# A change to a kernel

A Trainium2 kernel in Tile for eight cores. Each change is traced through the code before it is run; then its result is given, and at the end why.

## The inputs

From the reference program:

~~~python
D_MODEL = 2048
BATCH = 1
SEQ = 256
DEPTH = 1
CHUNK = 64
EPS = 1e-6
HALF_STEP = 0.5
D_FF = 5632
CONV_DIM = 1024
CONV_WIDTH = 31
RET_HEADS = 4
RET_QK_DIM = 256
RET_V_DIM = 512
RET_QK = RET_HEADS * RET_QK_DIM
RET_V = RET_HEADS * RET_V_DIM
ROPE_BASE = 10000.0
N_MOD_LAYER = 9
IN_COLS = 2 * CONV_DIM + 2 * RET_QK + 2 * RET_V + 2 * D_MODEL
kernel_name = "chunk_causal_conv_retention_hybrid"
_drawn_inputs = setup_float32
def setup_float32(seed: int = 0) -> dict:
    key = jax.random.key(0)
    ks = iter(jax.random.split(key, 32))
    L, D = DEPTH, D_MODEL
    def w(shape, fan_in):
        return jax.random.normal(next(ks), shape, jnp.float32) * (fan_in ** -0.5)
    def gain(shape):
        return 1.0 + 0.05 * jax.random.normal(next(ks), shape, jnp.float32)
    def bias(shape):
        return 0.02 * jax.random.normal(next(ks), shape, jnp.float32)
    return {
        "x": jax.random.normal(next(ks), (BATCH, SEQ, D), jnp.float32),
        "c": jax.random.normal(next(ks), (BATCH, D), jnp.float32),
        "ada_w": w((L, D, N_MOD_LAYER * D), D),
        "ada_b": bias((L, N_MOD_LAYER * D)),
        "ffn1_norm": gain((L, D)),
        "ffn1_w1": w((L, D, D_FF), D),
        "ffn1_w3": w((L, D, D_FF), D),
        "ffn1_w2": w((L, D_FF, D), D_FF),
        "mix_norm": gain((L, D)),
        "w_in": w((L, D, IN_COLS), D),
        "conv_dw_w": w((L, CONV_WIDTH, CONV_DIM), CONV_WIDTH),
        "conv_dw_b": bias((L, CONV_DIM)),
        "conv_ln_g": gain((L, CONV_DIM)),
        "conv_ln_b": bias((L, CONV_DIM)),
        "conv_pw_w": w((L, CONV_DIM, D), CONV_DIM),
        "ret_gn_g": gain((L, RET_V)),
        "ret_gn_b": bias((L, RET_V)),
        "ret_w_o": w((L, RET_V, D), RET_V),
        "w_out": w((L, D, D), D),
        "ffn2_norm": gain((L, D)),
        "ffn2_w1": w((L, D, D_FF), D),
        "ffn2_w3": w((L, D, D_FF), D),
        "ffn2_w2": w((L, D_FF, D), D_FF),
        "final_norm": gain((D,)),
        "ada_f_w": w((D, 2 * D), D),
        "ada_f_b": bias((2 * D,)),
    }
def setup_float32(seed=0):
    import zlib
    import numpy as np
    out = dict(_drawn_inputs(seed))
    spreads = {}
    factors = {'ffn1_norm': 2.854,
     'conv_dw_b': 8.0,
     'conv_ln_g': 5.811,
     'conv_ln_b': 34.281,
     'ret_gn_g': 4.753,
     'ret_gn_b': 30.437,
     'ffn2_norm': 3.407}
    for name, (base, spread) in spreads.items():
        noise = np.random.default_rng([zlib.crc32(name.encode()), seed]).standard_normal(out[name].shape)
        drawn = base * np.exp(spread * noise) if base else spread * noise
        out[name] = jnp.asarray(drawn.astype(out[name].dtype))
    for name, factor in factors.items():
        out[name] = (out[name] * factor).astype(out[name].dtype)
    return out
def setup_inputs():
    return {k: jnp.asarray(v).astype(jnp.bfloat16) for k, v in setup_float32(0).items()}
~~~

## The kernel

This version passes the check below. Parts that the changes do not touch are left out, as marked.

~~~python
import contextlib
import ml_dtypes
import numpy as np
import concourse.bass as bass
import concourse.tile as tile
from concourse import mybir
AF = mybir.ActivationFunctionType
OP = mybir.AluOpType
BF = mybir.dt.bfloat16
F32 = mybir.dt.float32
F16 = mybir.dt.float16
RG = [list(range(8))]
AX8 = ("core_a", "core_b", "hbm")
# ... lines 14 to 20 stand in the diff
def input_shard_spec():
    return {
        "x": (None, None, AX8),
        "ffn1_norm": (None, AX8),
        "mix_norm": (None, AX8),
        "ffn2_norm": (None, AX8),
        "final_norm": (AX8,),
        "ffn1_w1": (None, None, AX8),
        "ffn1_w3": (None, None, AX8),
# ... lines 30 to 36 stand in the diff
        "conv_ln_b": (None, AX8),
        "conv_pw_w": (None, None, AX8),
# ... lines 39 to 45 stand in the diff
    inv = 10000.0 ** (-np.arange(0, 256, 2, dtype=np.float64) / 256)
    ang = inv[:, None] * pos[None, :]
    rot = np.concatenate([np.cos(ang), np.sin(ang)], axis=1).astype(np.float32)
# ... lines 49 to 60 left out
class Order:
# ... lines 62 to 65 left out
    def spawn(self, gen):
        self.n += 1
        self.side.append((self.t, self.n, gen))
        self.run()
# ... lines 70 to 79 left out
    def pe(self, cost):
        self.t += cost
        self.run()
    def wait(self, events, key):
        while key not in events:
            self.t = max(self.t, min(e[0] for e in self.side))
            self.run()
def kernel(tc: tile.TileContext, ins: dict, outs: list) -> None:
# ... lines 88 to 93 left out
    V, S, G, T = nc.vector, nc.scalar, nc.gpsimd, nc.tensor
# ... lines 95 to 101 left out
    ):
# ... lines 103 to 107 left out
        def big(name):
            return pmm.tile([128, 512], F32, name=name, tag="mm")
        def small(name, shape=(128, 128), dt=F32):
            t = psm.tile([128, 2048 // mybir.dt.size(dt)], dt, name=name, tag="sm")
            n = 1
            for d in shape[1:]:
                n *= d
            v = t[:, 0:n]
            return v.rearrange("p (a b) -> p a b", a=shape[1]) if len(shape) == 3 else v
        def mm(out, lhsT, rhs, start, stop):
            T.matmul(out, lhsT, rhs, start=start, stop=stop, skip_group_check=True)
        chain = []
        def wload(out, in_):
# ... lines 121 to 144 left out
        def ktiles(ap2, k0, n, step=1):
            return ap2.rearrange("(k p) w -> p k w", p=128)[:, k0 : k0 + (n - 1) * step + 1 : step, :]
        def load_ada(j, name):
            t = wp.tile([128, 16, 256], BF, name=name, tag="ada", bufs=2)
            if j < 9:
                src = ins["ada_w"][0][:, bass.ds(spid * 256 + j * D, 256)]
            else:
                src = ins["ada_f_w"][:, bass.ds(spid * 256 + (j - 9) * D, 256)]
            for k in range(0, 16, 4):
                wload(t[:, k : k + 4, :], ktiles(src, k, 4))
            return t
        def load_ffn13(pre):
            ts = []
            for q in range(4):
                t = wp.tile([128, 4, 2 * FF + 64], BF, name=f"{pre}w13_{q}", tag="wf", bufs=8)
                for k in range(0, 4, 2):
                    k0 = KORD[4 * q + k]
                    wload(t[:, k : k + 2, 0:FF], ktiles(ins[pre + "w1"][0], k0, 2, 2))
                    wload(t[:, k : k + 2, FF + 64 : 2 * FF + 64], ktiles(ins[pre + "w3"][0], k0, 2, 2))
                ts.append(t)
            return ts
        def load_ffn2(pre):
            ts = []
# ... lines 168 to 180 stand in the diff
        rows1 = cp.tile([20, 128], BF, name="rows1")
        eye_f = cp.tile([128, 128], F32, name="eye_f")
        eye_b = cp.tile([128, 128], BF, name="eye_b")
        xin = cp.tile([128, 2, 256], BF, name="xin")
        S.dma_start(out=eye_b[:], in_=eye_d[:])
        S.dma_start(out=xin[:], in_=ins["x"][0].rearrange("(h p) f -> p h f", p=128))
        S.dma_start(out=rowsc[:], in_=ins["c"][0].rearrange("(k p) -> k p", p=128))
        S.dma_start(
            out=rows1[0:18, :],
# ... lines 190 to 197 stand in the diff
        aw_sc2 = load_ada(4, "aw_sc2")
        rot = cp.tile([128, 512], F16, name="rot")
        mask = cp.tile([128, 2, 128], F16, name="mask")
        sel = cp.tile([128, 2, 8], F32, name="sel")
        wi = [wp.tile([128, 4, 1536], BF, name=f"wi{q}", tag="wf", bufs=8) for q in range(4)]
# ... lines 203 to 205 left out
        aw_sh2 = load_ada(3, "aw_sh2")
# ... lines 207 to 210 left out
        wload(mask[:], mask_d[bass.ds(spid * 128, 128), :].rearrange("p (b c) -> p b c", b=2))
        wload(sel[:], sel_d[bass.ds(spid * 128, 128), :].rearrange("p (b c) -> p b c", b=2))
        for g in range(4):
            load_cols(512 + g * 256, spid * 256 + 4096 + g * 2048, 256)
# ... lines 215 to 232 stand in the diff
        rows2 = cp.tile([48, 128], BF, name="rows2")
        vecs = [
            ("mix_norm", ins["mix_norm"][0], 2),
            ("ffn2_norm", ins["ffn2_norm"][0], 2),
            ("final_norm", ins["final_norm"][:], 2),
# ... lines 238 to 243 left out
        col = {}
        at = 0
        for nm, src, n in vecs:
# ... lines 247 to 250 left out
        G.dma_start(out=rows2[at : at + 31, :], in_=ins["conv_dw_w"][0])
# ... lines 252 to 257 left out
        sch = Order()
        done = {}
# ... lines 260 to 263 left out
        def matvec(aw, bias, name):
            ps = small(name + "_ps", (128, 2))
            for t in range(2):
                for k in range(16):
                    mm(ps[:, t : t + 1], aw[:, k, t * 128 : (t + 1) * 128], cact[:, k : k + 1], k == 0, k == 15)
            m = cp.tile([128, 2], F32, name=name)
            V.tensor_tensor(m[:], ps, bias, OP.add)
            sch.t += 0.8
            return m
        def adab(j):
            return vt1[:, 2 * j : 2 * j + 2]
# ... lines 275 to 278 left out
        def half(g, name):
# ... lines 280 to 282 left out
        pool_last, pool_sends = [], []
# ... lines 284 to 290 left out
        def pool_step(ins):
            if pool_last:
                behind(ins, pool_last[-1])
            pool_last.append(ins)
        def sent(lead):
            ready, _, send, _ = nc.cur_bb.bb.instructions[-4:]
            if len(pool_sends) >= lead:
# ... lines 298 to 311 stand in the diff
            sent(3)
        def pow_rstd(ms, name, n=1):
            r = ap.tile([128, 2], F32, name=name, tag="rstd", bufs=4)
            i = G.tensor_tensor(r[:, 0:n], ms, nhalf[:, 0:n], OP.pow)
            pool_step(i.ins)
            return r
        def bcast(out_ps, vec):
            mm(out_ps, vec.to_broadcast([128, 128]), eye_f[:], True, True)
# ... lines 320 to 325 stand in the diff
        for h in range(2):
            ps = small(f"xtp{h}", (128, 2, 128), BF)
            for f in range(2):
                T.transpose(ps[:, f, :], xin[:, h, f * 128 : (f + 1) * 128], eye_b[:])
            V.tensor_copy(xT[h][:], ps)
            sq = f256(f"sq1{h}")
            S.activation(sq[:], xT[h][:], AF.Square)
            sq1.append(sq)
        ps = small("vtc", (128, 16), BF)
        T.transpose(ps, rowsc[:], eye_b[0:16, 0:16])
        cact = cp.tile([128, 16], BF, name="cact")
        S.activation(cact[:], ps, AF.Silu)
        ps = small("ss1", (128, 2))
        for h in range(2):
            for f in range(2):
                mm(ps[:, h : h + 1], sq1[h][:, f, :], ones_f[:], f == 0, f == 1)
# ... lines 342 to 368 stand in the diff
        vt2 = cp.tile([128, 48], F32, name="vt2s")
        dwd = cp.tile([128, 31, 128], BF, name="dwd")
        def prep_vt2():
            ps = small("vt2", (128, 48), BF)
            T.transpose(ps, rows2[:], eye_b[0:48, 0:48])
            V.tensor_copy(vt2[:], ps)
            for w in range(31):
# ... lines 376 to 413 stand in the diff
            bc = small(f"bc_{tag}")
            bcast(bc, r[:, 0:1])
            xn = f256(f"xn_{tag}")
            V.tensor_tensor(xn[:], xs[:], bc.unsqueeze(1).to_broadcast([128, 2, 128]), OP.mult)
            ho = ap.tile([128, 2, 128], BF, name=f"ho_{tag}", tag="ho", bufs=2)
# ... lines 419 to 436 stand in the diff
                        emit(ps[:, q * 128 : (q + 1) * 128], 2 * (4 * b + q) + f)
                        if q < 3:
                            sch.pe(cost / 4)
                    dst = send[:, 4 * b : 4 * b + 4, :]
                    src = ps[:].rearrange("p (a t) -> p a t", a=4)
                    if b == 0:
                        S.copy(dst, src)
                    else:
# ... lines 445 to 456 stand in the diff
            base = 640 if i == 10 else (i % 2) * (FF + 64) + (i // 2) * 128
            return w[n // 4][:, n % 4, base : base + 128]
        def copy_tail(t, k):
            S.copy(t[:, k : k + 2, FF : FF + 64], t[:, k : k + 2, 2 * FF : 2 * FF + 64])
        def ffn_act(u1, u3, dst, p, tag):
            s = ap.tile([128, 256], BF, name=f"s_{tag}", tag="sil", bufs=3)
            sz = 1
            for d in u1.shape[1:]:
                sz *= d
            sv = s[0:p, 0:sz]
            if len(u1.shape) == 3:
                sv = sv.rearrange("p (a b) -> p a b", a=u1.shape[1])
# ... lines 469 to 491 stand in the diff
                ps = big(f"up{tag}_{b}")
# ... lines 493 to 508 stand in the diff
                    for q in range(4):
                        j = 2 * (4 * (b % 2) + q) + b // 2
# ... lines 511 to 533 stand in the diff
                m = matvec(aw, bias, name)
                if gain == "half":
                    m = half(m, name + "h")
                elif gain is not None:
# ... lines 538 to 560 stand in the diff
            ps = small(f"s2_{tag}", (128, 2))
            for q, src in enumerate((data, sq)):
                for f in range(nt):
                    mm(ps[:, q : q + 1], src[:, f, :], ones_f[:], f == 0, f == nt - 1)
            sch.t += 0.3 * nt
# ... lines 566 to 572 stand in the diff
                sm = ap.tile([128, 2, 8], F32, name=f"s2m_{tag}", tag="s2m", bufs=2)
                V.tensor_tensor(sm[:], sa[:].rearrange("p r q -> p q r"), sel[:], OP.mult)
                V.tensor_reduce(tot[:], sm[:], mybir.AxisListType.X, OP.add)
            else:
                V.tensor_reduce(tot[:], sa[:].rearrange("p r q -> p q r"), mybir.AxisListType.X, OP.add)
# ... lines 578 to 594 left out
        def in_abq(h):
            ts = slice(h * 128, (h + 1) * 128)
            pair = [big(f"mx0{h}"), big(f"mxq{h}")]
            for i in range(4):
# ... lines 599 to 606 left out
                if i == 3:
                    t1, t2 = f256(f"t1{h}"), f256(f"t2{h}")
                    u = ps[:, 0:256].rearrange("p (f t) -> p f t", f=2)
                    cosb = rot[:, ts].unsqueeze(1).to_broadcast([128, 2, 128])
                    sinb = rot[:, 256 + h * 128 : 384 + h * 128].unsqueeze(1).to_broadcast([128, 2, 128])
                    V.tensor_tensor(t1[:], u, cosb, OP.mult)
                    V.tensor_tensor(t2[:], u, sinb, OP.mult)
                    qs = ap.tile([128, 2, 128], BF, name=f"qs{h}", tag="qs", bufs=2)
# ... lines 615 to 621 stand in the diff
            cps = big(f"cv{h}")
            for w in range(31):
                mm(cps[:, 0:128], dwd[:, w, :], ybuf[:, h * 128 + w : h * 128 + w + 128], w == 0, w == 30)
            yc, ysq = f256(f"yc{h}", 1), f256(f"ysq{h}", 1)
            db = vt2[:, col["dw_b"] : col["dw_b"] + 1]
            S.activation(yc[:, 0, :], cps[:, 0:128], AF.Identity, bias=db)
            S.activation(ysq[:, 0, :], cps[:, 0:128], AF.Square, bias=db)
            def ln():
# ... lines 630 to 633 left out
                S.activation(
# ... lines 635 to 637 left out
                    bias=vt2[:, col["ln_b"] : col["ln_b"] + 1],
                    scale=vt2[:, col["ln_g"] : col["ln_g"] + 1],
                )
                done[f"ln{h}"] = True
            sch.spawn(ln())
            sch.pe(2.0)
# ... lines 644 to 650 stand in the diff
            ps = big(f"mx2{h}")
            for i in range(2):
                proj(ps[:, i * 128 : (i + 1) * 128], 768 + i * 128, h)
                if i == 1:
                    S.activation(sg[h][:], ps[:, 0:256].rearrange("p (f t) -> p f t", f=2), AF.Silu)
                sch.pe(0.52)
        def gates(h):
            ps = big(f"mx3{h}")
            for i in range(4):
                proj(ps[:, i * 128 : (i + 1) * 128], 1024 + i * 128, h)
                if i == 3:
                    S.activation(tg[h][:], ps[:].rearrange("p (f t) -> p f t", f=4), AF.Tanh, scale=0.5)
                sch.pe(0.52)
# ... lines 664 to 670 stand in the diff
            for n, (mh, kind) in enumerate(blocks):
                for f in range(2):
                    mm(
# ... lines 674 to 702 left out
            for f in range(2):
                V.tensor_scalar(
# ... lines 705 to 707 left out
                    vt2[:, col["gn_b"] + f : col["gn_b"] + f + 1],
                    OP.mult,
                    OP.add,
                )
# ... lines 712 to 724 stand in the diff
                    mm(
                        ps[:, i * 128 : (i + 1) * 128],
                        wpw[:, k, i * 128 : (i + 1) * 128],
                        zall[h][:, k, 0, :],
                        k == 0,
                        k == 7,
                    )
            m = ap.tile([128, 4, 128], F32, name=f"m{h}", tag="m", bufs=1)
            mb = ap.tile([128, 2, 128], BF, name=f"mb{h}", tag="mb", bufs=2)
            V.scalar_tensor_tensor(
                m[:, 0:2], tg[h][:, 0:2], 1.0, ps[:, 0:256].rearrange("p (f t) -> p f t", f=2), OP.add, OP.mult
            )
            sch.pe(1.0)
            for i in range(2):
                o = big(f"yr{h}{i}")[:, 0:128]
                for k in range(16):
                    if k == 8:
                        sch.pe(0.52)
# ... lines 743 to 755 stand in the diff
        sch.wait(done, "n20")
        in_abq(0)
        sch.spawn(delayed(4.5, attend(0)))
        conv(0)
# ... lines 760 to 808 stand in the diff
~~~

## The check

Each version is built for the chip and then run in the instruction-level simulator with its race detector on. The run must end, and the outputs must be finite and agree with the reference within bounds. A version can fail by a data race, a semaphore race, a deadlock, NaN or inf, wrong values, a read of memory that it has not written, or a refusal by the build. The simulator fills memory that was never written with NaN and refuses most reads of bytes that still belong to an earlier tile. Tile gives a tile its slot at its first write; tiles of one tag take their slots in the order in which the code first writes them, while other ready work may be reordered; a deadlock over slots is found when the kernel is built.

## Change 1, to the kernel above

~~~diff
--- before.py
+++ after.py
@@ -14,7 +14,7 @@
 D = 2048
 FF = 704
 EPS = 1e-6
-FLIGHT = 730 * 1024
+FLIGHT = 800 * 1024
 KORD = [0, 2, 4, 6, 8, 10, 12, 14, 1, 3, 5, 7, 9, 11, 13, 15]
 SMALL = 2.3
 BIG = 3.3
@@ -30,7 +30,7 @@
         "ffn1_w2": (None, AX8, None),
         "ffn2_w1": (None, None, AX8),
         "ffn2_w3": (None, None, AX8),
-        "ffn2_w2": (None, AX8, None),
+        "ffn2_w2": (None, None, AX8),
         "conv_dw_w": (None, None, AX8),
         "conv_dw_b": (None, AX8),
         "conv_ln_g": (None, AX8),
@@ -39,7 +39,7 @@
         "ret_gn_g": (None, AX8),
         "ret_gn_b": (None, AX8),
         "ret_w_o": (None, None, AX8),
-        "w_out": (None, AX8, None),
+        "w_out": (None, None, AX8),
     }
 def _tables():
     pos = np.arange(256, dtype=np.float64)
@@ -168,13 +168,23 @@
             for q in range(2):
                 t = wp.tile([128, 3, D], BF, name=f"{pre}w2_{q}", tag="wf", bufs=8)
                 w = ins[pre + "w2"][0]
-                if q == 1:
-                    G.memset(t[64:128, 2, :], 0.0)
                 for k in range(3):
                     p = 64 if q * 3 + k == 5 else 128
                     r = q * 384 + k * 128
                     for c in range(0, D, 1024):
                         wload(t[0:p, k, c : c + 1024], w[r : r + p, c : c + 1024])
+                ts.append(t)
+            return ts
+        def load_w2b():
+            w = ins["ffn2_w2"][0].rearrange("(r q) c -> q r c", r=8)
+            ts = []
+            for q in range(2):
+                t = wp.tile([128, 24, 256], BF, name=f"w2b_{q}", tag="wf", bufs=8)
+                for b in range(3):
+                    at = (3 * q + b) * 128
+                    p = min(128, FF - at)
+                    for r in (0, 4):
+                        wload(t[0:p, 8 * b + r : 8 * b + r + 4, :], w[at : at + p, r : r + 4, :])
                 ts.append(t)
             return ts
         rowsc = cp.tile([16, 128], BF, name="rowsc")
@@ -190,8 +200,8 @@
             in_=ins["ada_b"][0].rearrange("(j q p) -> j q p", j=9, p=128)[:, bass.ds(apid * 2, 2), :],
         )
         S.dma_start(out=rows1[18:20, :], in_=ins["ffn1_norm"][0].rearrange("(k p) -> k p", p=128))
+        aw_sh1 = load_ada(0, "aw_sh1")
         aw_sc1 = load_ada(1, "aw_sc1")
-        aw_sh1 = load_ada(0, "aw_sh1")
         w13 = load_ffn13("ffn1_")
         w2 = load_ffn2("ffn1_")
         aw_g1 = load_ada(2, "aw_g1")
@@ -215,18 +225,17 @@
         aw_g2 = load_ada(5, "aw_g2")
         wpw = wp.tile([128, 8, 256], BF, name="wpw")
         wro = wp.tile([128, 16, 256], BF, name="wro")
-        wout = wp.tile([128, 2, D], BF, name="wout")
+        wout = wp.tile([128, 16, 256], BF, name="wout")
         for k in range(0, 8, 4):
             wload(wpw[:, k : k + 4], ktiles(ins["conv_pw_w"][0], k, 4))
         aw_sc3 = load_ada(7, "aw_sc3")
         for k in range(0, 16, 4):
             wload(wro[:, k : k + 4], ktiles(ins["ret_w_o"][0], k, 4))
-        for k in range(2):
-            for c in range(0, D, 1024):
-                wload(wout[:, k, c : c + 1024], ins["w_out"][0][k * 128 : (k + 1) * 128, c : c + 1024])
+        for k in range(0, 16, 4):
+            wload(wout[:, k : k + 4], ktiles(ins["w_out"][0], k, 4))
         aw_sh3 = load_ada(6, "aw_sh3")
         w13b = load_ffn13("ffn2_")
-        w2b = load_ffn2("ffn2_")
+        w2b = load_w2b()
         aw_g3 = load_ada(8, "aw_g3")
         aw_scf = load_ada(10, "aw_scf")
         aw_shf = load_ada(9, "aw_shf")
@@ -298,14 +307,16 @@
                 behind(ready, pool_sends[-lead])
             pool_step(send)
             pool_sends.append(send)
-        def gather(dst, src, stream, pattern="R p f -> S p R f", lead=2):
-            with tc.collective(replica_groups=RG, shared_outs=[dst], sems=1, stream=stream) as cc:
+        def turn():
+            return f"s{len(pool_sends) % 8}"
+        def gather(dst, src, lead=2):
+            with tc.collective(replica_groups=RG, shared_outs=[dst], sems=1, stream=turn()) as cc:
                 (recv,) = cc.sems
-                inc = cc.remote_dma_broadcast_einops(dst, src, remote_sem=recv, repeat=pattern)
+                inc = cc.remote_dma_broadcast_einops(dst, src, remote_sem=recv, repeat="R p f -> S p R f")
                 cc.wait_inc(recv, inc, acquire=[dst])
             sent(lead)
-        def all_to_all(dst, src, stream):
-            with tc.collective(replica_groups=RG, shared_outs=[dst], sems=1, stream=stream) as cc:
+        def all_to_all(dst, src):
+            with tc.collective(replica_groups=RG, shared_outs=[dst], sems=1, stream=turn()) as cc:
                 (recv,) = cc.sems
                 inc = cc.remote_dma_broadcast_einops(dst, src, remote_sem=recv, rearrange="R p S f -> S p R f")
                 cc.wait_inc(recv, inc, acquire=[dst])
@@ -320,6 +331,8 @@
             sch.t += 0.22
         def f256(name, nt=2):
             return ap.tile([128, nt, 128], F32, name=name, tag="f256" if nt == 2 else "f128", bufs=7 if nt == 2 else 4)
+        def wide(name, h, n=2048):
+            return ap.tile([128, 8 * 258], BF, name=name, tag=f"qk{h}", bufs=1)[:, 0:n]
         V.tensor_copy(eye_f[:], eye_b[:])
         xT = [ap.tile([128, 2, 128], F32, name=f"xT{h}") for h in range(2)]
         sq1 = []
@@ -342,27 +355,27 @@
         ss1 = cp.tile([128, 2], F32, name="ss1b")
         V.tensor_copy(ss1[:], ps)
         ssa1 = cp.tile([128, 8, 2], F32, name="ssa1")
-        gather(ssa1[:], ss1[:], "st0", lead=9)
+        gather(ssa1[:], ss1[:], lead=9)
         ps = small("vt1", (128, 20), BF)
         T.transpose(ps, rows1[:], eye_b[0:20, 0:20])
         vt1 = cp.tile([128, 20], F32, name="vt1s")
         V.tensor_copy(vt1[:], ps)
+        sh1 = matvec(aw_sh1, adab(0), "sh1")
+        sha = cp.tile([128, 8, 2], F32, name="sha")
+        gather(sha[:], sh1[:], lead=9)
         sc1 = matvec(aw_sc1, adab(1), "sc1")
         gs1 = gain_scale(sc1, vt1[:, 18:20], "gs1")
-        raw = [ap.tile([128, 8, 256], BF, name=f"raw{f}", tag=f"qk{f}", bufs=1) for f in range(2)]
+        raw = [wide(f"raw{f}", f).rearrange("p (r t) -> p r t", r=8) for f in range(2)]
         xs1 = ap.tile([128, 2, 2, 128], BF, name="xs1")
         for f in range(2):
             for h in range(2):
                 V.tensor_scalar(xs1[:, f, h, :], xT[h][:, f, :], gs1[:, f : f + 1], None, OP.mult)
-            gather(raw[f][:], xs1[:, f].rearrange("p h t -> p (h t)"), f"h{f}", lead=9)
+            gather(raw[f], xs1[:, f].rearrange("p h t -> p (h t)"), lead=9)
         tot = cp.tile([128, 2], F32, name="tot1")
         V.tensor_reduce(tot[:], ssa1[:].rearrange("p r q -> p q r"), mybir.AxisListType.X, OP.add)
         ms = cp.tile([128, 2], F32, name="ms1")
         V.tensor_scalar(ms[:], tot[:], 1.0 / D, EPS, OP.mult, OP.add)
         r1 = pow_rstd(ms[:], "rstd1", 2)
-        sh1 = matvec(aw_sh1, adab(0), "sh1")
-        sha = cp.tile([128, 8, 2], F32, name="sha")
-        gather(sha[:], sh1[:], "st1", lead=9)
         bc1 = small("bc1", (128, 2, 128))
         for h in range(2):
             bcast(bc1[:, h, :], r1[:, h : h + 1])
@@ -376,38 +389,52 @@
                 G.tensor_scalar(
                     dwd[:, w, :], eye_f[:], vt2[:, col["dw"] + w : col["dw"] + w + 1], 0.5, OP.mult, OP.mult
                 )
-        hT2 = ap.tile([128, 2, 16, 128], BF, name="hT2")
-        def norm_steps(h, gs, sh, tag, got, g):
-            xs, sq = f256(f"xs_{tag}"), f256(f"sq_{tag}")
+        hT2 = ap.tile([128, 2, 8, 258], BF, name="hT2")
+        def hk(h, k):
+            return hT2[:, h, k // 2, (k % 2) * 128 : (k % 2) * 128 + 128]
+        def residual(h, tag, g, got, acc):
+            sq = f256(f"sq_{tag}")
             while g not in mods:
                 yield 0.3
             for f in range(2):
                 x = xT[h][:, f, :]
-                part = ap.tile([128, 128], F32, name=f"rs_{tag}{f}", tag="rs", bufs=2)
-                V.tensor_reduce(part[:], got[:, f].rearrange("p r t -> p t r"), mybir.AxisListType.X, OP.add)
-                V.scalar_tensor_tensor(x, part[:], mods[g][:, f : f + 1], x, OP.mult, OP.add)
+                if got is not None:
+                    part = ap.tile([128, 128], F32, name=f"rs_{tag}{f}", tag="rs", bufs=2)[:]
+                    V.tensor_reduce(part, got[:, f].rearrange("p r t -> p t r"), mybir.AxisListType.X, OP.add)
+                else:
+                    part = acc[:, f * 128 : (f + 1) * 128]
+                V.scalar_tensor_tensor(x, part, mods[g][:, f : f + 1], x, OP.mult, OP.add)
                 S.activation(sq[:, f, :], x, AF.Square)
-                if f == 0:
+                if f == 0 and got is not None:
                     yield 1.2
             yield 0.5
+            return sq
+        def square_sums(tag, sq):
             ps = small(f"ss_{tag}", (128, 1))
             for f in range(2):
                 mm(ps, sq[:, f, :], ones_f[:], f == 0, f == 1)
             sch.t += 0.4
+            return ps
+        def power(tag, parts):
+            tot = ap.tile([128, 1], F32, name=f"tot_{tag}", tag="tot", bufs=4)
+            V.tensor_reduce(tot[:], parts.rearrange("p r o -> p (r o)"), mybir.AxisListType.X, OP.add)
+            ms = ap.tile([128, 1], F32, name=f"ms_{tag}", tag="ms", bufs=4)
+            V.tensor_scalar(ms[:], tot[:], 1.0 / D, EPS, OP.mult, OP.add)
+            return pow_rstd(ms[:], f"rstd_{tag}")
+        def norm_steps(h, gs, sh, tag, g, got=None, acc=None):
+            sq = yield from residual(h, tag, g, got, acc)
+            xs = f256(f"xs_{tag}")
+            ps = square_sums(tag, sq)
             ss = ap.tile([128, 1], F32, name=f"ssb_{tag}", tag="ssb", bufs=4)
             V.tensor_copy(ss[:], ps)
             ssa = ap.tile([128, 8, 1], F32, name=f"ssa_{tag}", tag="ssa", bufs=4)
-            gather(ssa[:], ss[:], f"st{h}", lead=3)
+            gather(ssa[:], ss[:], lead=3)
             yield SMALL
             while gs not in mods:
                 yield 0.3
             for f in range(2):
                 V.tensor_scalar(xs[:, f, :], xT[h][:, f, :], mods[gs][:, f : f + 1], None, OP.mult)
-            tot = ap.tile([128, 1], F32, name=f"tot_{tag}", tag="tot", bufs=4)
-            V.tensor_reduce(tot[:], ssa[:].rearrange("p r o -> p (r o)"), mybir.AxisListType.X, OP.add)
-            ms = ap.tile([128, 1], F32, name=f"ms_{tag}", tag="ms", bufs=4)
-            V.tensor_scalar(ms[:], tot[:], 1.0 / D, EPS, OP.mult, OP.add)
-            r = pow_rstd(ms[:], f"rstd_{tag}")
+            r = power(tag, ssa[:])
             yield 1.0
             while sh not in mods:
                 yield 0.3
@@ -419,18 +446,17 @@
             for f in range(2):
                 V.tensor_scalar(ho[:, f, :], xn[:, f, :], mods[sh][:, f : f + 1], None, OP.add)
             return ho
-        def norm_chain(h, gs, sh, tag, got, g):
-            yield BIG - 0.6
-            ho = yield from norm_steps(h, gs, sh, tag, got, g)
-            gather(
-                hT2[:, h].rearrange("p (r f) t -> p r (f t)", r=8), ho[:].rearrange("p f t -> p (f t)"), f"h{h}"
-            )
+        def norm_chain(h, gs, sh, tag, g, got=None, acc=None):
+            if got is not None:
+                yield BIG - 0.6
+            ho = yield from norm_steps(h, gs, sh, tag, g, got, acc)
+            gather(hT2[:, h, :, 0:256], ho[:].rearrange("p f t -> p (f t)"))
             yield 1.0 + BIG
             done[tag] = True
         def send_halves(h, tag, emit, cost, between=None):
-            got = ap.tile([128, 2, 8, 128], BF, name=f"got_{tag}", tag=f"qk{h}", bufs=1)
-            for f in range(2):
-                send = ap.tile([128, 8, 128], BF, name=f"send_{tag}{f}", tag="send", bufs=3)
+            got = wide(f"got_{tag}", h).rearrange("p (f r t) -> p f r t", f=2, r=8)
+            for f in range(2):
+                send = send_buf()
                 for b in range(2):
                     ps = big(f"dn{tag}_{f}{b}")
                     for q in range(4):
@@ -445,12 +471,17 @@
                         V.tensor_copy(dst, src)
                     if f == 1 and b == 1:
                         break
-                    if b == 1 and between:
+                    if b == 0 and f == 0 and between:
                         between()
                     sch.pe(cost / 4)
-                all_to_all(got[:, f], send[:], f"a{h}{f}")
+                all_to_all(got[:, f], send)
             sch.t += cost / 4
             return got
+        sends = ap.tile([128, 3, 8, 128], BF, name="sends", tag="zx", bufs=1)
+        nsend = [0]
+        def send_buf():
+            nsend[0] += 1
+            return sends[:, nsend[0] % 3]
         aT = ap.tile([128, 2, 6, 128], BF, name="aT")
         V.memset(aT[64:128, :, 5, :], 0.0)
         def w13_tile(w, n, i):
@@ -469,23 +500,45 @@
             S.activation(sv, u1, AF.Silu)
             V.tensor_tensor(dst, sv, u3, OP.mult)
         def up_first(w, tag):
-            ps = [big(f"up{tag}_{b}") for b in range(6)]
+            ps = [big(f"up{tag}_{b}") for b in range(4)]
             for n, k in enumerate(KORD):
-                hk = raw[k % 2][:, k // 2, :]
+                hr = raw[k % 2][:, k // 2, :]
+                if n == 8:
+                    V.memset(w2[1][64:128, 2, :], 0.0)
                 if n % 2 == 0:
                     copy_tail(w[n // 4], n % 4)
-                V.tensor_tensor(hk.rearrange("p (h t) -> p h t", h=2), hk.rearrange("p (h t) -> p h t", h=2), bc1, OP.mult)
-                S.activation(hk, hk, AF.Identity, bias=sha[:, k // 2, k % 2 : k % 2 + 1])
-                for i in range(11):
-                    o = ps[i // 2][:, (i % 2) * 256 : (i % 2) * 256 + 256]
-                    mm(o, w13_tile(w, n, i), hk, n == 0 and i % 2 == 0, n == 15)
-                sch.pe(1.35)
-            for b in range(5):
-                v = ps[b][:].rearrange("p (i h t) -> p i h t", i=2, h=2)
-                ffn_act(v[:, 0], v[:, 1], aT[:, :, b, :], 128, f"{tag}{b}_")
-            v = ps[5][:, 0:256].rearrange("p (h t) -> p h t", h=2)
-            ffn_act(v[0:64], v[64:128], aT[0:64, :, 5, :], 64, f"{tag}t_")
+                V.tensor_tensor(hr.rearrange("p (h t) -> p h t", h=2), hr.rearrange("p (h t) -> p h t", h=2), bc1, OP.mult)
+                S.activation(hr, hr, AF.Identity, bias=sha[:, k // 2, k % 2 : k % 2 + 1])
+                for i in range(2):
+                    mm(ps[0][:, i * 256 : i * 256 + 256], w13_tile(w, n, i), hr, n == 0 and i == 0, n == 15)
+                for i in range(9):
+                    o = ps[1 + i // 4][:, (i % 4) * 128 : (i % 4) * 128 + 128]
+                    mm(o, w13_tile(w, n, i + 2), hr[:, 0:128], n == 0 and i % 4 == 0, n == 15)
+                sch.pe(0.9)
+            v = ps[0][:].rearrange("p (i h t) -> p i h t", i=2, h=2)
+            ffn_act(v[:, 0], v[:, 1], aT[:, :, 0, :], 128, f"{tag}0_")
+            for b in range(2):
+                v = ps[1 + b][:].rearrange("p (j i t) -> p j i t", i=2, t=128)
+                ffn_act(v[:, :, 0], v[:, :, 1], aT[:, 0, 1 + 2 * b : 3 + 2 * b, :], 128, f"{tag}{1 + b}_")
+            ffn_act(ps[3][0:64, 0:128], ps[3][64:128, 0:128], aT[0:64, 0, 5, :], 64, f"{tag}t_")
+        def up_rest(w, tag, bs):
+            for b in bs:
+                ps = big(f"up{tag}_{b}")
+                v = ps[:].rearrange("p (i t) -> p i t", i=4)
+                for i in range(2 * b, min(2 * b + 2, 11)):
+                    for n, k in enumerate(KORD):
+                        mm(v[:, i % 2], w13_tile(w, n, i), raw[k % 2][:, k // 2, 128:256], n == 0, n == 15)
+                        if n == 7:
+                            sch.pe(0.52)
+                    if i < 10:
+                        sch.pe(0.52)
+                if b == 5:
+                    ffn_act(v[0:64, 0], v[64:128, 0], aT[0:64, 1, 5, :], 64, f"{tag}t_")
+                    sch.pe(0.52)
+                else:
+                    ffn_act(v[:, 0], v[:, 1], aT[:, 1, b, :], 128, f"{tag}{b}_")
         def up_half(w, h, tag, extra={}):
+            every = wp.tile([128, 3, 8, 2, 128], BF, name=f"aT_{tag}", tag="wf", bufs=8)
             for b in range(6):
                 if b in extra:
                     extra[b]()
@@ -493,16 +546,46 @@
                 v = ps[:].rearrange("p (i t) -> p i t", i=4)
                 for i in range(2 * b, min(2 * b + 2, 11)):
                     for n, k in enumerate(KORD):
-                        mm(v[:, i % 2], w13_tile(w, n, i), hT2[:, h, k, :], n == 0, n == 15)
+                        mm(v[:, i % 2], w13_tile(w, n, i), hk(h, k), n == 0, n == 15)
                         if n == 7:
                             sch.pe(0.52)
                     if i == 10:
                         ffn_act(v[0:64, 0], v[64:128, 0], aT[0:64, h, 5, :], 64, f"{tag}t_")
                     elif i % 2 == 1:
                         ffn_act(v[:, 0], v[:, 1], aT[:, h, b, :], 128, f"{tag}{i}_")
+                    if b % 2 == 1 and (i % 2 == 1 or i == 10):
+                        gather(
+                            every[:, b // 2].rearrange("p r b t -> p r (b t)"),
+                            aT[:, h, b - 1 : b + 1, :].rearrange("p b t -> p (b t)"),
+                            lead=3,
+                        )
                     sch.pe(0.52)
-        def down_first(w, h, tag, between):
-            got = ap.tile([128, 2, 8, 128], BF, name=f"got_{tag}", tag=f"qk{h}", bufs=1)
+            return every
+        def up_half_first(w, h, tag):
+            every = wp.tile([128, 3, 8, 2, 128], BF, name=f"aT_{tag}", tag="wf", bufs=8)
+            ps = [big(f"up{tag}_{b}") for b in range(3)]
+            for n, k in enumerate(KORD):
+                if n % 2 == 0:
+                    copy_tail(w[n // 4], n % 4)
+                for i in range(11):
+                    o = ps[i // 4][:, (i % 4) * 128 : (i % 4) * 128 + 128]
+                    mm(o, w13_tile(w, n, i), hk(h, k), n == 0 and i % 4 == 0, n == 15)
+                sch.pe(0.73)
+            for b in range(3):
+                v = ps[b][:].rearrange("p (j i t) -> p j i t", i=2, t=128)
+                if b < 2:
+                    ffn_act(v[:, :, 0], v[:, :, 1], aT[:, h, 2 * b : 2 * b + 2, :], 128, f"{tag}{b}_")
+                else:
+                    ffn_act(v[:, 0, 0], v[:, 0, 1], aT[:, h, 4, :], 128, f"{tag}{b}_")
+                    ffn_act(v[0:64, 1, 0], v[64:128, 1, 0], aT[0:64, h, 5, :], 64, f"{tag}t_")
+                gather(
+                    every[:, b].rearrange("p r b t -> p r (b t)"),
+                    aT[:, h, 2 * b : 2 * b + 2, :].rearrange("p b t -> p (b t)"),
+                    lead=3,
+                )
+            return every
+        def down_first(w, h, tag):
+            got = hT2[:, 1 - h].rearrange("p r t -> p (r t)")[:, 0:2048].rearrange("p (f r t) -> p f r t", f=2, r=8)
             ps = [big(f"dn{tag}_{b}") for b in range(4)]
             for k in range(6):
                 for b in range(4):
@@ -511,23 +594,26 @@
                         o = ps[b][:, q * 128 : (q + 1) * 128]
                         mm(o, w[k // 3][:, k % 3, j * 128 : (j + 1) * 128], aT[:, h, k, :], k == 0 and q == 0, k == 5)
                 sch.pe(1.05)
-                if k == 3:
-                    between()
-            for f in range(2):
-                send = ap.tile([128, 8, 128], BF, name=f"send_{tag}{f}", tag="send", bufs=3)
+            for f in range(2):
+                send = send_buf()
                 for b in range(2):
                     src = ps[2 * f + b][:].rearrange("p (a t) -> p a t", a=4)
                     (S.copy if b == 0 else V.tensor_copy)(send[:, 4 * b : 4 * b + 4, :], src)
-                all_to_all(got[:, f], send[:], f"a{h}{f}")
+                all_to_all(got[:, f], send)
             return got
         def down_half(w, h, tag, between=None):
             def emit(o, j):
                 for k in range(6):
                     mm(o, w[k // 3][:, k % 3, j * 128 : (j + 1) * 128], aT[:, h, k, :], k == 0, k == 5)
             return send_halves(h, tag, emit, 1.6, between)
+        def down_piece(ps, every, i):
+            for n in range(16):
+                k = 16 * i + n
+                mm(ps[:, 0:256], every[:, i, n % 8, n // 8, :], w2b[k // 24][:, k % 24, :], k == 0, k == 47)
         sch.t = 0.0
         prep_vt2()
         up_first(w13, "f1")
+        up_rest(w13, "f1r", (1, 2))
         mods = {}
         def mod(name, aw, bias, gain=None):
             def run():
@@ -538,23 +624,26 @@
                     m = gain_scale(m, vt2[:, col[gain] : col[gain] + 2], name + "g")
                 mods[name] = m
             return run
-        rs0 = down_first(w2, 0, "f10", mod("g1", aw_g1, adab(2), "half"))
-        sch.spawn(norm_chain(0, "sc2", "sh2", "n20", rs0, "g1"))
-        rs1 = down_half(w2, 1, "f11")
-        sch.spawn(norm_chain(1, "sc2", "sh2", "n21", rs1, "g1"))
+        rs0 = down_first(w2, 0, "f10")
+        sch.spawn(norm_chain(0, "sc2", "sh2", "n20", "g1", got=rs0))
+        up_rest(w13, "f1r", (3,))
+        mod("g1", aw_g1, adab(2), "half")()
+        up_rest(w13, "f1r", (4,))
         mod("sc2", aw_sc2, adab(4), "mix_norm")()
-        mod("sh2", aw_sh2, adab(3))()
+        up_rest(w13, "f1r", (5,))
+        rs1 = down_half(w2, 1, "f11", mod("sh2", aw_sh2, adab(3)))
+        sch.spawn(norm_chain(1, "sc2", "sh2", "n21", "g1", got=rs1))
         ybuf = ap.tile([128, 288], BF, name="ybuf")
         V.memset(ybuf[:, 0:30], 0.0)
         zall = {}
-        qkall = [ap.tile([128, 8, 2, 128], BF, name=f"qk{h}", tag=f"qk{h}", bufs=1) for h in range(2)]
+        qkall = [wide(f"qk{h}", h) for h in range(2)]
         vtok = [ap.tile([128, 256], BF, name=f"vtok{h}") for h in range(2)]
         zs = [ap.tile([128, 3, 128], BF, name=f"zs{h}") for h in range(2)]
         sg = [ap.tile([128, 2, 128], BF, name=f"sg{h}") for h in range(2)]
         tg = [ap.tile([128, 4, 128], BF, name=f"tg{h}") for h in range(2)]
         def proj(o, lo, h):
             for k in range(16):
-                mm(o, wi[k // 4][:, k % 4, lo : lo + 128], hT2[:, h, k, :], k == 0, k == 15)
+                mm(o, wi[k // 4][:, k % 4, lo : lo + 128], hk(h, k), k == 0, k == 15)
                 if k == 7:
                     sch.pe(0.52)
         def two_stats(h, tag, data, sq, nt, n, pair):
@@ -566,7 +655,7 @@
             ss = ap.tile([128, 2], F32, name=f"s2b_{tag}", tag="s2b", bufs=4)
             V.tensor_copy(ss[:], ps)
             sa = ap.tile([128, 8, 2], F32, name=f"s2a_{tag}", tag="s2a", bufs=4)
-            gather(sa[:], ss[:], f"st{h}", lead=3)
+            gather(sa[:], ss[:], lead=3)
             yield SMALL
             tot = ap.tile([128, 2], F32, name=f"s2t_{tag}", tag="s2t", bufs=4)
             if pair:
@@ -615,7 +704,7 @@
                     V.tensor_tensor(qs[:, 0, :], t1[:, 0, :], t2[:, 1, :], OP.subtract)
                     V.tensor_tensor(qs[:, 1, :], t2[:, 0, :], t1[:, 1, :], OP.add)
                     gather(
-                        qkall[h][:].rearrange("p r f t -> p r (f t)"), qs[:].rearrange("p f t -> p (f t)"), f"q{h}"
+                        qkall[h].rearrange("p (r t) -> p r t", r=8), qs[:].rearrange("p f t -> p (f t)")
                     )
                 sch.pe(0.52)
         def conv(h):
@@ -644,7 +733,7 @@
         def in_v(h):
             ps = big(f"mx1{h}")
             for k in range(16):
-                mm(ps[:, 0:256], hT2[:, h, k, :], wi[k // 4][:, k % 4, 512:768], k == 0, k == 15)
+                mm(ps[:, 0:256], hk(h, k), wi[k // 4][:, k % 4, 512:768], k == 0, k == 15)
             S.copy(vtok[h][:], ps[:, 0:256])
             sch.pe(2.1)
         def in_g(h):
@@ -664,7 +753,7 @@
         def attend(h):
             qoff = (tpid // 2) * 512
             koff = (tpid // 2) * 512 + 256
-            flat = [q[:].rearrange("p r f t -> p (r f t)") for q in qkall]
+            flat = qkall
             ps = big(f"sc{h}")
             blocks = [(h, 0)] if h == 0 else [(1, 0), (0, 1)]
             pT = ap.tile([128, 2, 128], BF, name=f"pT{h}", tag="pT", bufs=2)
@@ -712,13 +801,14 @@
             V.tensor_tensor(zs[h][:, 1:3, :], on[:], sg[h][:], OP.mult)
             while f"ln{h}" not in done:
                 yield 0.3
-            zall[h] = ap.tile([128, 8, 3, 128], BF, name=f"zall{h}", tag="zall", bufs=1)
+            zall[h] = ap.tile([128, 8, 3, 128], BF, name=f"zall{h}", tag="zx" if h else "zall", bufs=1)
             gather(
-                zall[h][:].rearrange("p r f t -> p r (f t)"), zs[h][:].rearrange("p f t -> p (f t)"), f"q{h}"
+                zall[h][:].rearrange("p r f t -> p r (f t)"), zs[h][:].rearrange("p f t -> p (f t)")
             )
             yield 1.5 + BIG
             done[f"z{h}"] = True
         def branch_out(h):
+            every = wide(f"mb{h}", h).rearrange("p (i r t) -> p i r t", i=2, r=8)
             ps = big(f"yo{h}")
             for i in range(2):
                 for k in range(8):
@@ -743,13 +833,32 @@
                     mm(o, wro[:, k, i * 128 : (i + 1) * 128], zall[h][:, k // 2, 1 + k % 2, :], k == 0, k == 15)
                 V.scalar_tensor_tensor(m[:, 2 + i], tg[h][:, 2 + i], 1.0, o, OP.add, OP.mult)
                 V.tensor_tensor(mb[:, i], m[:, i], m[:, 2 + i], OP.add)
+                gather(every[:, i], mb[:, i], lead=3)
                 sch.pe(0.52)
-            return mb
-        def mix_down(h, mb):
-            def emit(o, j):
-                for k in range(2):
-                    mm(o, wout[:, k, j * 128 : (j + 1) * 128], mb[:, k, :], k == 0, k == 1)
-            return send_halves(h, f"mo{h}", emit, 0.53)
+            return every
+        def mix_chain(h, every, gs, sh, tag, g):
+            yield BIG - 1.0
+            ps = big(f"mo{h}")
+            for i in range(2):
+                for r in range(8):
+                    for f in range(2):
+                        mm(
+                            ps[:, f * 128 : (f + 1) * 128],
+                            wout[:, 2 * r + i, f * 128 : (f + 1) * 128],
+                            every[:, i, r, :],
+                            i == 0 and r == 0 and f == 0,
+                            i == 1 and r == 7,
+                        )
+                sch.t += 1.05
+                yield 0.1
+            yield 0.3
+            yield from norm_chain(h, gs, sh, tag, g, acc=ps)
+        def to_tokens(h):
+            ps = small(f"tok{h}", (128, 256))
+            for f in range(2):
+                T.transpose(ps[:, f * 128 : (f + 1) * 128], xT[h][:, f, :], eye_f[:])
+            V.tensor_copy(xT[h][:].rearrange("p f t -> p (f t)"), ps)
+            sch.t += 0.4
         def delayed(d, gen):
             yield d
             yield from gen
@@ -760,49 +869,85 @@
         in_v(0)
         in_g(0)
         sch.wait(done, "n21")
+        gates(0)
         in_abq(1)
         conv(1)
         in_v(1)
         sch.spawn(attend(1))
+        mod("g2", aw_g2, adab(5), "half")()
+        sch.wait(done, "z0")
+        sch.spawn(mix_chain(0, branch_out(0), "sc3", "sh3", "n30", "g2"))
         in_g(1)
-        mod("g2", aw_g2, adab(5), "half")()
-        gates(0)
         mod("sc3", aw_sc3, adab(7), "ffn2_norm")()
-        sch.wait(done, "z0")
-        mb0 = branch_out(0)
-        rs0 = mix_down(0, mb0)
-        sch.spawn(norm_chain(0, "sc3", "sh3", "n30", rs0, "g2"))
         gates(1)
         mod("sh3", aw_sh3, adab(6))()
         sch.wait(done, "z1")
-        mb1 = branch_out(1)
-        rs1 = mix_down(1, mb1)
-        sch.spawn(norm_chain(1, "sc3", "sh3", "n31", rs1, "g2"))
-        yall = [ap.tile([128, 8, 256], BF, name=f"yall{h}", tag=f"qk{h}", bufs=1) for h in range(2)]
-        def finish(h, rs):
-            yield BIG - 0.6
-            ho = yield from norm_steps(h, "scf", "shf", f"nf{h}", rs, "g3")
-            yield 0.9
-            ps = small(f"ft{h}", (128, 256), BF)
-            for f in range(2):
-                T.transpose(ps[:, f * 128 : (f + 1) * 128], ho[:, f, :], eye_b[:])
-            yt = ap.tile([128, 256], BF, name=f"yt{h}")
-            V.tensor_copy(yt[:], ps)
-            gather(yall[h][:], yt[:], f"h{h}")
-            nc.sync.dma_start(
-                out=outs[0][0][h * 128 : (h + 1) * 128, :], in_=yall[h][:].rearrange("p r f -> p (r f)")
-            )
+        sch.spawn(mix_chain(1, branch_out(1), "sc3", "sh3", "n31", "g2"))
+        rows_f = {}
+        def row(name, vec):
+            ps = small(name + "_rp", (128, 256))
+            for f in range(2):
+                bcast(ps[:, f * 128 : (f + 1) * 128], vec[:, f : f + 1])
+            if name == "shf":
+                t = f256("shf_row")[:].rearrange("p f t -> p (f t)")
+            else:
+                t = cp.tile([128, 256], F32, name=name + "_row")[:]
+            V.tensor_copy(t, ps)
+            rows_f[name] = t
+        shB = wp.tile([128, 8, 256], F32, name="shB", tag="ada", bufs=2)
+        def shift_rows():
+            mod("shf", aw_shf, vt2[:, col["fb"] : col["fb"] + 2])()
+            row("shf", mods["shf"])
+            gather(shB[:], rows_f["shf"][:], lead=3)
+        def scale_rows():
+            mod("scf", aw_scf, vt2[:, col["fb"] + 2 : col["fb"] + 4], "final_norm")()
+            row("scf", mods["scf"])
+        def gate_rows():
+            mod("g3", aw_g3, adab(8), "half")()
+            row("g3", mods["g3"])
+        def outputs(h, ps):
+            x = f256(f"xo{h}")[:].rearrange("p f t -> p (f t)")
+            sq = f256(f"sqo{h}")[:].rearrange("p f t -> p (f t)")
+            yt = ap.tile([128, 258], BF, name=f"yt{h}")
+            V.tensor_tensor(x, ps[:, 0:256], rows_f["g3"][:], OP.mult)
+            V.tensor_tensor(x, x, xT[h][:].rearrange("p f t -> p (f t)"), OP.add)
+            S.activation(sq, x, AF.Square, accum_out=yt[:, 256:258].bitcast(F32))
+            V.tensor_tensor(yt[:, 0:256], x, rows_f["scf"][:], OP.mult)
+            flat = wide(f"yall{h}", h, 8 * 258)
+            ya = flat.rearrange("p (r f) -> p r f", r=8)
+            gather(flat.bitcast(F32).rearrange("p (r f) -> p r f", r=8), yt[:].bitcast(F32))
+            yield BIG
+            r = power(f"f{h}", ya[:, :, 256:258].bitcast(F32))
+            yield 1.0
+            o = outs[0][0][h * 128 : (h + 1) * 128, :].rearrange("p (r f) -> p r f", r=8)
+            scaled = []
+            for q in range(5, 8):
+                y = f256(f"ys{h}{q}")[:].rearrange("p f t -> p (f t)")
+                S.activation(y, ya[:, q, 0:256], AF.Identity, scale=r[:, 0:1])
+                scaled.append(y)
+            for q0, q1 in ((0, 2), (2, 5)):
+                y = ya[:, q0:q1, 0:256]
+                V.scalar_tensor_tensor(y, y, r[:, 0:1], shB[:, q0:q1, :], OP.mult, OP.add)
+                nc.sync.dma_start(out=o[:, q0:q1, :], in_=y)
+            for q in range(5, 8):
+                pool_step(G.tensor_tensor(ya[:, q, 0:256], scaled[q - 5], shB[:, q, :], OP.add).ins)
+            nc.sync.dma_start(out=o[:, 5:8, :], in_=ya[:, 5:8, 0:256])
             done[f"fin{h}"] = True
-        for t in w13b:
-            for k in (0, 2):
-                copy_tail(t, k)
+        V.memset(w2b[1][64:128, 16:24, :], 0.0)
         sch.wait(done, "n30")
-        up_half(w13b, 0, "f20", {5: mod("g3", aw_g3, adab(8), "half")})
-        rs0 = down_half(w2b, 0, "f20", mod("scf", aw_scf, vt2[:, col["fb"] + 2 : col["fb"] + 4], "final_norm"))
-        sch.spawn(finish(0, rs0))
+        every0 = up_half_first(w13b, 0, "f20")
         sch.wait(done, "n31")
-        up_half(w13b, 1, "f21", {1: mod("shf", aw_shf, vt2[:, col["fb"] : col["fb"] + 2])})
-        rs1 = down_half(w2b, 1, "f21")
-        sch.spawn(finish(1, rs1))
+        every1 = up_half(w13b, 1, "f21", {1: lambda: to_tokens(0), 3: lambda: to_tokens(1)})
+        dn = [big(f"dn2{h}") for h in range(2)]
+        for i, rows in enumerate((gate_rows, scale_rows, shift_rows)):
+            down_piece(dn[0], every0, i)
+            sch.pe(2.1)
+            rows()
+            sch.pe(0.4)
+        sch.spawn(outputs(0, dn[0]))
+        for i in range(3):
+            down_piece(dn[1], every1, i)
+            sch.pe(2.1)
+        sch.spawn(outputs(1, dn[1]))
         sch.wait(done, "fin1")
         sch.wait(done, "fin0")
~~~

### Trace

1. Hunks in order.
 - FLIGHT 730K to 800K.
 - `ffn2_w2` and `w_out` become column shards.
 - `load_ffn2` loses its Pool memset; `load_w2b` is new (tag "wf").
 - `aw_sh1` loads before `aw_sc1` (tag "ada").
 - `wout` is `[128,16,256]`.
 - Streams become `turn()`.
 - `wide` (tags qk0/qk1, 8*258 columns) carries raw, got_f11, qk, mb, yall.
 - `hT2` is `[128,2,8,258]`, read through `hk`.
 - `norm_steps` is split; `acc` may be PSUM.
 - `sends` shares tag "zx" with zall1.
 - `up_first` uses 4 banks; `up_rest`, `up_half_first`, `down_piece`, `mix_chain`, `to_tokens`, `outputs` are new.
 - The main order changes: `gates(0)` earlier, `in_g(1)` later.

2. w2b indices. Local `ffn2_w2` is [5632,256]; `"(r q) c -> q r c", r=8` gives q=704. Block 3q+b starts at row at=128*(3q+b). First trip: at=0, p=128, columns 0:4 and 4:8. Last: at=640, p=64, columns 16:24. The unwritten rows 64..127 get `V.memset(w2b[1][64:128, 16:24, :], 0.0)`. In `down_piece`, k=16i+n means block 2i+n//8 and core n%8, and `every[:, i, n % 8, n // 8, :]` names the same pair. For k=47: tile 1, column 23, block 5, core 7. Start at 0 and stop at 47 are on one bank. Rows 64..127 of block 5 in `every` come from aT, zeroed by `V.memset(aT[64:128, :, 5, :], 0.0)`. The contraction is complete and finite.

3. `w2` padding. Does anything read it before the memset at n==8 of `up_first`? Its only readers are `down_first` and `down_half`, later in the code. The DMA writes `t[0:64]` there, the memset `64:128`. Disjoint, and both are written before the read.

4. `up_first` banks. ps[0] holds tiles 0,1 at 256 columns; ps[1..3] hold tiles 2..5, 6..9, 10. Start is set only at n==0 on the first region of each bank. The Trainium skill's PSUM page says a `first_mm` clears the has_written bits of the whole 2 KiB bank and that a later unflagged matmul overwrites where the bit is clear; so the neighbours' first writes overwrite, then add. `v[:, :, 0]` of ps[1] is w1 tiles 2 and 4, going to aT blocks 1 and 2: `1 + 2 * b : 3 + 2 * b` agrees. `up_rest` fills half 1 of blocks 1..5, all before `down_half(w2, 1, ...)`; `down_first` reads half 0 only. `up_half_first` has the same one-start-per-bank form over three banks.

5. "wf", 8 slots. Write order: w13 x4, w2 x2, wi x4, w13b x4, w2b x2, every0, every1. wi2 waits for a w13 tile, whose last reader is `up_rest(...,(5,))`. Could a matvec before that need a load queued behind wi2? The g1 and sc2 matvecs use aw_g1 and aw_sc2, both loaded ahead of the wi tiles. aw_sh2 is used inside `down_half`, after `up_rest` 5. No cycle. w2b and the two `every` tiles need the four wi tiles, last read in `gates(1)`, emitted before the memset of w2b.

6. "ada", 2 slots: sh1, sc1, g1, sc2, sh2, g2, sc3, sh3, g3, scf, shf, shB. Consumption follows that order: sh1 then sc1 (moved together), g1, sc2, sh2, g2, sc3, sh3, then g3, scf, shf in the last loop. shf needs g3's slot, released in the i=0 trip; shB needs scf's, released in the i=1 trip, and is written in the i=2 trip. shB is 8*256*4 = 8192 bytes, equal to an ada tile.

7. qk slots. qk0: raw0, qk0, mb0, yall0. mb0 is first written in `branch_out(0)`. Does attend(1) still read qk0 afterwards? `sch.spawn(attend(1))` comes first, and between its def and the score matmul loop header no yield stands; those reads are emitted first. qk1: raw1, got_f11, qk1, mb1, yall1; raw1's last read is `up_rest` 5. Each is closed by code order.

8. `got` in `hT2[:, 1]`. 2064 columns flattened, 0:2048 viewed as 2*8*128. Peers write it by `all_to_all`, later by the n21 gather; both name it in `shared_outs`, with a ready instruction ahead of the send. The residual read of got_f10 is emitted well before norm_chain(1) gathers. Columns 256:258 are read by nobody.

9. `sends`: counts 1,2,3,4 give slices 1,2,0,1. The fourth overwrites slice 1 while the first send may read it; it is one tracked tile, so that is a WAR edge. zall1, also 8*3*128, follows in attend(1), after the last send.

10. Mix. `wout[:, 2 * r + i, ...]` against `every[:, i, r, :]`: row 256r+128i, as gathered. In `residual` with acc, in0 is PSUM and in1 is SBUF x: one PSUM tensor input, which the skill's PSUM page allows VectorE.

11. Output. `bcast` gives out[i,j]=vec[j], so rows lie along the free axis; xT is transposed by `to_tokens` after n31. yt is 258 bf16 = 129 fp32, the sum at byte 512, 4-aligned, written by `accum_out`. Eight times 129 fills yall wholly. Pool adds use SBUF only. yall columns 0..4 go through VectorE, 5..7 through scaled tiles and Pool; each is stored after its write.

12. `in_g(1)` moved. attend(1) reads `sg[h]` in `V.tensor_tensor(zs[h][:, 1:3, :], on[:], sg[h][:], OP.mult)`; the printed ln guard follows that read. Could it be emitted before sg[1] is written? From the spawn, main spends 0.8 (g2), about 3.08 in `branch_out(0)`, then 1.56 in `in_g(1)`: about 5.4 units if z0 is already done. attend(1) must spend its left-out yields plus at least `SMALL` = 2.3 in `two_stats`, and likely a pow wait. The attend lines that settle this are left out; the printed lines show no failure, but the margin may be narrow.

13. z0's time. attend(0) starts near 8.7 after n20, while attend(1) is spawned near 23 after it, so z0 probably adds nothing to step 12.

14. Streams. `turn()` counts sends equally on all cores, so names agree; the rule for reuse after eight is inside the builder and not shown. Space: two 1024-byte rows and a few small pads are added, and shf_row borrows an f256 slot; left-out tiles prevent a total.

15. Weighing: index maps, zero padding, slot order and PSUM flags all close. The riskiest new access is attend(1)'s read of sg[1], for which only emission timing is available; the riskiest shared memory, `hT2[:, 1]`, is closed by `shared_outs=[dst]`. The forecast is that the version will pass, with the sg[1] order and tight SBUF as the remaining doubts.

Verdict before the run: it passes the check (chance of passing: 68 in 100).

### Result

The version passed the check.

## Why change 1 passed

A near version produced NaN or inf:

~~~text
concourse.bass_interp.WorkerFailure: Worker process crashed during simulation: 4 (exit code 1), 7 (exit code 1)
Worker 4 raised bass_rust.NonfiniteError: yt0_2946 has 1 nan elements, 0.0030281007751937986%
(The other workers' errors are in this exception's `raised`, and on stderr.)
~~~

From that version to this one:

~~~diff
--- before.py
+++ after.py
@@ -15,5 +15,5 @@
 FF = 704
 EPS = 1e-6
-FLIGHT = 730 * 1024
+FLIGHT = 800 * 1024
 KORD = [0, 2, 4, 6, 8, 10, 12, 14, 1, 3, 5, 7, 9, 11, 13, 15]
 SMALL = 2.3
@@ -914,6 +914,7 @@
             S.activation(sq, x, AF.Square, accum_out=yt[:, 256:258].bitcast(F32))
             V.tensor_tensor(yt[:, 0:256], x, rows_f["scf"][:], OP.mult)
-            ya = wide(f"yall{h}", h, 8 * 258).rearrange("p (r f) -> p r f", r=8)
-            gather(ya, yt[:])
+            flat = wide(f"yall{h}", h, 8 * 258)
+            ya = flat.rearrange("p (r f) -> p r f", r=8)
+            gather(flat.bitcast(F32).rearrange("p (r f) -> p r f", r=8), yt[:].bitcast(F32))
             yield BIG
             r = power(f"f{h}", ya[:, :, 256:258].bitcast(F32))
~~~

The delicate place is the mixed tile `yt`: columns 0 to 255 are bf16 values, and columns 256:258 hold one fp32 sum of squares from `accum_out=yt[:, 256:258].bitcast(F32)`. The near version sent it as bf16 with `gather(ya, yt[:])`. The low 16 bits of an fp32 sum are arbitrary mantissa bits; where bits 14 to 7 are all ones and the rest of the fraction is not zero, they read as a bf16 NaN though the sum is finite.

The message fits: it names `yt0_2946` with 1 NaN element, and 1 of 128 x 258 = 33024 elements is 0.0030281 per cent. The message gives no index, but in the run that passed columns 0 to 255 of `ya` are read as bf16 and the outputs are finite, which places the element in the sum's columns.

This version passes `flat.bitcast(F32)` and `yt[:].bitcast(F32)`, 129 words a row. Each word takes its exponent from its upper half: a finite bf16 of the pair, or the sum's own top half. So finite data stays finite, and the bytes sent are the same. The diff's other change, `FLIGHT`, does not touch the dtype in which `yt` is read; the lines that use it are left out. `power` reads the sum back through `ya[:, :, 256:258].bitcast(F32)`.

The deciding rule is read from the message's percentage, which counts 33024 bf16 elements, together with the pass under fp32 views: the simulator tests an operand for finiteness in the dtype of its access. No run shows what a chip does with the bf16 form.

The trace in hindsight. Step 11 came nearest: it places the sum at byte 512 and counts 129 fp32 words, but checks only alignment and size, never whether the fp32 halves are finite as bf16, which is what the fp32 views of the gather settle. Step 8 is false: "Columns 256:258 are read by nobody". The flat 0:2048 of `hT2[:, 1]` spans seven whole rows of 258 (1806 columns) and 242 of the eighth, so got_f10 is written and read through those columns of the first seven. Step 7 rests on attend's left-out lines without saying so, while steps 12 and 14 name what is not shown to them; the pass settles, for this run, the doubts over sg[1], stream reuse and space.

To carry over. Where a tile mixes bf16 data with an fp32 value stored in two bf16 columns, check the dtype of every access that covers both: a bf16 view of the fp32 halves can read as NaN, while an fp32 view of finite bf16 pairs cannot.
